# A change to a kernel

A Trainium2 kernel in raw Bass. Each change is traced through the code before it is run; then its result is given, and at the end why.

## The inputs

From the reference program:

~~~python
D_MODEL = 1024
BATCH = 1
SEQ = 512
DEPTH = 2
D_FF = 2816
N_SUB = 3
W_A = D_MODEL // 2
W_B = D_MODEL // 2
H_A = 8
DH_A = W_A // H_A
G_B = 8
DG_B = W_B // G_B
CONV_A = 4
CONV_B = 31
LRU_C = 8.0
W_C = D_MODEL
H_C = 8
DH_C = W_C // H_C
CHUNK = 128
EPS = 1e-6
_first_inputs = first_inputs
_narrow_inputs = first_inputs
GRID_W = 64
CTX_LEN = 256
N_EVEN = (DEPTH + 1) // 2
N_ODD = DEPTH // 2
RWKV_HEAD = 64
RWKV_HEADS = (3 * D_MODEL // 4) // RWKV_HEAD
RWKV_W = RWKV_HEADS * RWKV_HEAD
LORA_W = 64
LORA_A = 64
FOUR_GROUPS = 4
FOUR_W = D_MODEL - RWKV_W
FOUR_GROUP_W = FOUR_W // FOUR_GROUPS
MIX_W = RWKV_W + FOUR_W
N_SHIFT = 3 * RWKV_W + 2 * LORA_W + 2 * LORA_A
EVEN_IN = N_SHIFT + RWKV_W + 2 * FOUR_W
RWKV_GN_EPS = 64e-5
RET_HEADS = 8
RET_HEAD = D_MODEL // RET_HEADS
RET_W = RET_HEADS * RET_HEAD
ODD_IN = 4 * RET_W
RET_CHUNK = 128
ROPE_BASE = 10000.0
_drawn_inputs = setup_inputs
def setup_inputs(seed=0):
    out = dict(first_inputs(seed))
    for name, value in second_inputs(seed + 1).items():
        if name != "x":
            out[name + "_2"] = value
    return out
def setup_inputs(seed=0):
    import zlib
    import numpy as np
    out = dict(_drawn_inputs(seed))
    spreads = {}
    factors = {'ev_w2_2': 7.648,
     'ev_a2_2': 4.03,
     'ev_r_k_2': 3.781,
     'ev_lnx_g_2': 11.574,
     'ev_lnx_b_2': 28.88,
     'norm_post_2': 2.675}
    for name, (base, spread) in spreads.items():
        noise = np.random.default_rng([zlib.crc32(name.encode()), seed]).standard_normal(out[name].shape)
        drawn = base * np.exp(spread * noise) if base else spread * noise
        out[name] = __import__('jax').numpy.asarray(drawn.astype(out[name].dtype))
    for name, factor in factors.items():
        out[name] = (out[name] * factor).astype(out[name].dtype)
    return out
~~~

## The kernel

This version passes the check below. Parts that the changes do not touch are left out, as marked.

~~~python
from contextlib import ExitStack, contextmanager
import numpy as np
import concourse.bass as bass
from concourse import mybir
F32 = mybir.dt.float32
F32R = mybir.dt.float32r
ALU = mybir.AluOpType
ACT = mybir.ActivationFunctionType
AX = mybir.AxisListType
P = 128
D = 1024
DB = D // P
SEQ = 512
CTX = 256
TOK = SEQ + CTX
# ... lines 16 to 22 left out
RW = 768
RB = RW // P
DECAY = float(np.exp(-0.5))
CH = 128
RAW = 4
# ... lines 28 to 97 left out
        same = (i[:, None] // (2 * n)) == (i[None, :] // (2 * n))
# ... lines 99 to 112 left out
    time = []
# ... lines 114 to 212 left out
    S.early = {2: tiles[0:2], 3: tiles[2:4]}
def early_hi(act, K, S, base, c):
    n = base + c
    act.wait_ge(K.landed[n % RAW], 16 * (n // RAW + 1))
    act.activation(S.early[c][HI], K.raw[:, n % RAW], ACT.Copy).then_inc(K.hi_ready, 1)
def early_lo(pool, K, S, base, c):
    n = base + c
    pool.wait_ge(K.hi_ready, n + 1)
    pool.tensor_tensor(S.early[c][LO], K.raw[:, n % RAW], S.early[c][HI].bitcast(F32), ALU.subtract).then_inc(K.lo_ready, 1)
def split_all(pool, K, phase, tiles, ahead=0):
    for g, (seg, counts) in enumerate(zip(phase, tiles)):
        step = RAW // int(np.gcd(RAW, seg.per))
# ... lines 225 to 341 left out
def pre_act(act, K, S, mods, carried=False):
# ... lines 343 to 352 left out
def pre_dve(dve, K, S, mods, gain, banks, carried=False):
# ... lines 354 to 362 left out
    def low(b):
        dve.wait_ge(S.h_hi, b + 1)
        for sl, _, _, shift in mods:
            ins = dve.scalar_tensor_tensor(S.h[:, LO, b, sl], K.sq[:, b % 2, sl], shift[:, b:b + 1],
                                           S.h[:, HI, b, sl].bitcast(F32), ALU.add, ALU.subtract)
        ins.then_inc(S.h_ready, 1)
# ... lines 369 to 387 left out
def post_dve(dve, K, S, mods, gain, res, banks, after_pre=True, pre_count=None, before=None):
    width = width_of(mods)
    for n, (_, _, gate) in enumerate(mods):
# ... lines 391 to 415 left out
def post_pool(pool, K, S, mods, after_pre=True):
# ... lines 417 to 469 left out
def quick_pre_act(act, K, S, base, shift, update=True):
# ... lines 471 to 482 left out
def quick_pre_dve(dve, K, S, shift, update=True):
    def step(b):
# ... lines 485 to 501 left out
    def low(b):
        dve.wait_ge(S.h_hi, b + 1)
        dve.scalar_tensor_tensor(S.h[:, LO, b, :], S.tp[b % 2][:], shift[:, b:b + 1], S.h[:, HI, b, :].bitcast(F32),
                                 ALU.add, ALU.subtract).then_inc(S.h_ready, 1)
# ... lines 506 to 524 left out
def quick_pre_pool(pool, K, S, base, update=True):
# ... lines 526 to 560 left out
def border_dve(dve, K, S, index, gate, gain, res, bank_of, bank, before=None):
# ... lines 562 to 596 left out
    step = K.root_next[:]
# ... lines 598 to 619 left out
def quick_post_dve(dve, K, S, gate, gain, res, before=None):
# ... lines 621 to 686 left out
    for n, gate in enumerate(gates):
# ... lines 688 to 742 left out
        S = Names()
# ... lines 744 to 752 left out
        S.sb = lambda name, shape, dt=F32: K.sbuf(ctx, name, shape, dt)
        S.psum = lambda name, shape, dt=F32: K.psum(ctx, name, shape, dt)
# ... lines 755 to 805 left out
        S.rows_in = (K.pool_sem("rows_in0"), K.pool_sem("rows_in1"))
# ... lines 807 to 811 left out
        S.y = K.z
# ... lines 813 to 816 left out
        part = S.psum("ada_part", [P, 2, ADA_W])
# ... lines 818 to 928 left out
def ffn_phase(K, index, layer, sub, which, carry=True):
# ... lines 930 to 933 left out
    shift, scale, gate = (K.mod_cols(layer, sub, kind) for kind in range(3))
    tiles = (8, 8, FB - 16)
    with phase(K, *norm_names("post"), *SUB_SEMS, *BORDER_SEMS, "silu_ready", "prod_ready",
               "hid_hi", "hid_ready", "steps", "lam_z", split=False) as S:
        S.ada_part = S.psum("ada_part", [P, 2, ADA_W])
        S.ada_cols = K.sums
        S.tp = [S.psum(f"scaled{i}", [P, 512]) for i in range(2)]
# ... lines 941 to 945 left out
        S.h, S.y = K.h_first, K.z
        S.ssqz, S.cross = prod[:, 0, :], prod[:, 1, :]
        banks = [S.psum(f"acc{i}", [P, 512]) for i in range(3)] + [K.spare]
        down_bank = lambda n: banks[n % 4][:]
        S.side = S.ada_part.rearrange("p a b -> p (a b)")
        early_weights(S, hid[:, LO], FB - 8)
        update = index > 0
        with nc.Block() as block:
# ... lines 954 to 1010 left out
            def _(pe):
                done = 0
# ... lines 1013 to 1053 left out
            def _(dve):
                quick_pre_dve(dve, K, S, shift, update)
                done, base = 0, 0
# ... lines 1057 to 1097 left out
def out_pe(pe, K, S, seg, operand, banks_of, ready, done=0):
# ... lines 1099 to 1103 left out
def out_act(act, K, S, seg, banks_of, width, first_split, quick=None):
# ... lines 1105 to 1119 left out
def mixer_ab_phase(K, index, layer, sub):
# ... lines 1121 to 1123 left out
    shift, scale, gate = (K.mod_cols(layer, sub, kind) for kind in range(3))
# ... lines 1125 to 1128 left out
    with phase(K, *norm_names("post"), "scaled", "h_hi", "h_ready", "fac_ready", *BORDER_SEMS, "gate_ready", "v_ready", "ax_ready", "ag_ready",
# ... lines 1130 to 1146 left out
        S.h, ri, th, mf = K.h_first, K.r_i, K.tanh, K.m_full
        S.ssqz, S.cross = xc[:, 2, :], xc[:, 3, :]
        banks = [S.psum(f"acc{i}", [P, 512]) for i in range(3)] + [K.spare]
        S.tp = [S.psum(f"scaled{i}", [P, 512]) for i in range(2)]
# ... lines 1151 to 1155 left out
        S.side = stat[:]
# ... lines 1157 to 1159 left out
        with nc.Block() as block:
# ... lines 1161 to 1348 left out
            def _(dve):
# ... lines 1350 to 1353 left out
                done = 0
# ... lines 1355 to 1360 left out
                def conv_b(b, done, beside={}):
                    dve.wait_ge(S.v_ready, v_order.index(b) + 1)
                    for k in range(CONV_B):
# ... lines 1364 to 1366 left out
                        if k >= 2:
                            dve.wait_ge(S.conv_b, done - 1)
                            ins = dve.scalar_tensor_tensor(vc[:, b, :] if k == CONV_B - 2 else acc, src, col, acc,
                                                           ALU.mult, ALU.add)
                        else:
                            if done:
                                dve.wait_ge(S.conv_b, done)
# ... lines 1374 to 1379 left out
                    dve.wait_ge(S.conv_b, done)
# ... lines 1381 to 1396 left out
                done = conv_b(0, done, {8: lambda: gated(1)})
                done = conv_b(1, done)
                gated(2)
                deviation(0)
                dve.wait_ge(S.conv_b, done)
# ... lines 1402 to 1422 left out
                done = conv_b(2, done)
                dve.wait_ge(S.conv_b, done)
# ... lines 1425 to 1459 left out
def mixer_c_phase(K, index, layer, sub):
# ... lines 1461 to 1463 left out
    shift, scale, gate = (K.mod_cols(layer, sub, kind) for kind in range(3))
    NC = SEQ // CH
    with phase(K, *norm_names("post"), "scaled", "h_hi", "h_ready", "fac_ready", *BORDER_SEMS, "z_ready", "mean_ps", "mean", "mean_spread",
# ... lines 1467 to 1470 left out
        S.ws_in, S.mask_in = K.pool_sem("ws_in"), K.pool_sem("mask_in")
# ... lines 1472 to 1478 left out
        S.h = K.h_first
        S.ssqz, S.cross = mf[:, 0, :], mf[:, 1, :]
# ... lines 1481 to 1485 left out
        S.tp = [S.psum(f"scaled{i}", [P, 512]) for i in range(2)]
# ... lines 1487 to 1489 left out
        S.side = stat[:]
        early_weights(S, mo[:, LO], 0)
        out_banks = lambda n: [(banks[n % 2][:], LAT)]
        with nc.Block() as block:
# ... lines 1494 to 1634 left out
            def _(dve):
                quick_pre_dve(dve, K, S, shift)
                dve.wait_ge(S.mask_in, 32)
                low = mask.rearrange("p (a c) -> p a c", a=1).broadcast_to([P, 4, P])
                for h in range(2):
                    dve.wait_ge(S.ws_ps, h + 1)
                    dve.tensor_tensor(wst[:, 4 * h:4 * h + 4, :],
                                      mixp[h].rearrange("p (a c) -> p a c", a=4), low,
# ... lines 1643 to 1690 left out
                                 rows[:, t, :]).then_inc(S.stored, 16)
                sp.wait_ge(S.stored, 16 * NT)
LORA_BLOCKS = 2
SHIFT_BLOCKS = 3 * RB + LORA_BLOCKS
GATE_R, FOUR, GATE_F = SHIFT_BLOCKS, SHIFT_BLOCKS + RB, SHIFT_BLOCKS + RB + 2
# ... lines 1696 to 1703 stand in the diff
def gate_load(sp, K, c, parts, landed):
    sp.dma_start(K.raw[:, gate_slots(c)[1], parts, :], K.gate_source(GATES[c][0])[:, parts, :]).then_inc(landed, 16)
def gate_hi(act, K, c, parts, ready):
    hi, lo = gate_slots(c)
    act.activation(K.gate_w[:, hi, parts, :], K.raw[:, lo, parts, :], ACT.Copy).then_inc(ready, 1)
# ... lines 1709 to 1712 left out
def gate_tile(pe, K, c, k, outs):
    for p, (wp, ap) in enumerate(PASSES):
# ... lines 1715 to 1719 left out
def even_in_phase(K, index, layer):
    nc, A, u = K.nc, K.A, K.u
    (seg,) = K.weights.phases[index]
    pre_mods = [(sl, x, K.mod2_cols(layer, v, 1), K.mod2_cols(layer, v, 0))
                for v, (sl, x) in enumerate(((LAT, K.x), (CON, K.xc)))]
# ... lines 1725 to 1730 left out
        S.h = K.h
# ... lines 1732 to 1893 left out
SUBBLOCK = 32
def even_scan_phase(K):
    nc, A, u = K.nc, K.A, K.u
    NCH = TOK // CH
    ORDER = ((4, 5, 0, 1, 2, 3), (5, 4, 3, 2, 1, 0))
    SLOTS, N = 6, SUBBLOCK
    PAIRS, PARTS_M = NCH // 2, CH // N
    SIDES = (slice(0, 64), slice(64, 128))
    THREE = TOK // 2
    TOKENS = (slice(0, THREE), slice(THREE, TOK))
    HALVES = (SIDES, SIDES[::-1])
    PA, AA, DA, PS, AS, DS = 7, 6, 5, 4, 2, 3
    ROWS = 2 * NCH * 2 * PARTS_M
    FIRST_LOW = NCH * SLOTS - PAIRS
    HALF = ROWS // 2
    NG = len(GATES)
    GATES_DONE = 2 * (NG - 1)
    with phase(K, "tables", "cleared", "late_ready", "late_out", *(f"gate_in{i}" for i in range(4)), "gate_hi", "gate_lo", "gate_done", "pp", "pa", "pd", "pq", "omk", "lw", "low_ps", "low_copied", "low_out0",
# ... lines 1912 to 1933 left out
        U = []
        for d in range(2):
            U.append(Names(
# ... lines 1937 to 1940 left out
                wide=S.psum(f"chunk{d}", [P, 2, 512]), low=S.psum(f"state{d}", [P, 512]),
# ... lines 1942 to 1952 left out
        prep_bank = S.psum("prep", [P, 2, 512])
        late_ps = lambda n: K.first_gate if n == 0 else [(U[n % 2].wide[:, 0, :], LAT), (U[n % 2].wide[:, 1, 0:CTX], CON)]
        both = [(prep_bank[:, 0, :], LAT), (prep_bank[:, 1, 0:CTX], CON)]
# ... lines 1956 to 1960 left out
        def total(b, k, signals, extra=0):
            return b * (NCH * signals) + (k * signals + extra)
        def prep(engine, c, name):
            return c * len(PREP[engine]) + ((PREP if c > 1 else PREP_FIRST)[engine].index(name) + 1)
        gate_in = (S.gate_in0, S.gate_in1, S.gate_in2, S.gate_in3)
# ... lines 1966 to 1979 stand in the diff
                        n = SLOTS * k + slot
                        if b + 1 < RB:
# ... lines 1982 to 1987 stand in the diff
                                low(b + 2, n - FIRST_LOW)
                    step(b, k, between)
        def following(b, k):
            if k + 1 < NCH:
                return b, k + 1
            return (b + 1, 0) if b + 1 < RB else None
        with nc.Block() as block:
            @block.sync
            def _(sp):
                sp.dma_start(strict, A["strict"].rearrange("p (i j) -> p i j", i=N)).then_inc(S.tables, 16)
                sp.dma_start(masks[:], A["masks"].rearrange("m s t -> s m t")).then_inc(S.tables, 16)
                def gate(g):
                    if g >= 6:
                        sp.wait_ge(S.gate_done, g - 5)
                    gate_load(sp, K, *half(g), gate_in[g % 4])
                def load(b):
                    for d in range(2):
                        for w, name in enumerate(("ev_w2_2", "ev_a2_2")):
                            sp.dma_start(lw[64 * d:64 * d + 64, w, :],
                                         A[name][0, d][:, at(b * P, P)]).then_inc(S.lw, 16)
                def send(c, d, gates=()):
                    for n in range(PAIRS):
                        pair = d * PAIRS + n
                        sp.wait_ge(S.low_copied, c * (2 * PAIRS) + (pair + 1))
# ... lines 2012 to 2015 left out
                def gather(c, d):
                    for pair in range(d * PAIRS, d * PAIRS + PAIRS):
                        sp.wait_ge(low_out[pair % 4], c * (32 if pair % 4 < 2 else 16) + (32 if pair >= 4 else 16))
                    sp.dma_start(inst_of(c)[HALF * d:HALF * d + HALF], diagonal(K.low_dram[d])).then_inc(S.low_in, 16)
                def scatter(c):
                    sp.wait_ge(S.solved, c + 1)
                    if c:
                        for V in U:
                            for landed in V.image_in:
                                sp.wait_ge(landed, c * (NCH // 2) * 32)
# ... lines 2026 to 2037 left out
                def images(c, k):
                    for d in range(2):
                        V = U[d]
# ... lines 2041 to 2045 left out
                def late():
                    sp.wait_ge(S.pd, prep("dve", RB - 1, "bonus"))
                    sp.wait_ge(S.late_out, 16 * NG)
                    for first, row, n in ((RB, FOUR_ROW, 4), (0, GATE_ROWS[0], 4), (4, GATE_ROWS[4], 2)):
                        sp.dma_start(u[:, row:row + n, :],
                                     K.late_dram[first:first + n].rearrange("n p t -> p n t")).then_inc(S.late_in, 16)
                    sp.dma_start(K.feat[:], A["dft_feat"]).then_inc(S.late_in, 16)
# ... lines 2053 to 2055 left out
                sp.wait_ge(S.pp, prep("pe", 0, "rate1"))
# ... lines 2057 to 2066 left out
                sp.wait_ge(S.gate_done, GATES_DONE)
# ... lines 2068 to 2071 left out
                sp.wait_ge(S.pp, prep("pe", 1, "rate1"))
                load(2)
                def exchange(c):
                    if c < RB:
# ... lines 2076 to 2078 left out
                    if c < RB:
# ... lines 2080 to 2082 left out
                for b in range(RB):
                    if b == 4:
                        late()
                    for k in range(3, NCH):
                        images(b, k)
                    if b + 3 < RB:
                        sp.wait_ge(S.pp, prep("pe", b + 2, "rate1"))
                        load(b + 3)
                    if b + 1 < RB:
# ... lines 2092 to 2098 left out
            def _(pool):
                def invert(c):
                    inst = inst_of(c)
                    base = c * (2 * N - 2)
                    pool.wait_ge(S.low_in, c * 32 + 32)
                    pool.memset(inst.rearrange("p i j -> p (i j)")[:, 0:N * N:N + 1], 1.0).then_inc(S.solving, 2)
                    for n in range(1, N - 1):
                        rows, way, shape = slice(n + 1, N), slice(0, n), [ROWS, N - 1 - n, n]
                        part = outer[0:ROWS, 0:(N - 1 - n) * n].rearrange("p (i c) -> p i c", c=n)
                        pool.wait_ge(S.solving, base + 2 * n)
                        pool.tensor_tensor(part, inst[:, rows, n:n + 1].broadcast_to(shape),
                                           inst[:, n:n + 1, way].broadcast_to(shape), ALU.mult).then_inc(S.solving, 1)
                        pool.wait_ge(S.solving, base + 2 * n + 1)
                        pool.tensor_tensor(inst[:, rows, way], inst[:, rows, way], part, ALU.add).then_inc(S.solving, 1)
                    pool.wait_ge(S.solving, base + 2 * N - 2)
                    pool.sem_inc(S.solved, 1)
                def prepare(c, split=lambda name: None):
                    def op(name, out, a, b, alu, *waits):
                        split(name)
                        for engine, what in waits:
                            pool.wait_ge({"act": S.pa, "dve": S.pd, "pool": S.pq}[engine], prep(engine, c, what))
                        pool.tensor_tensor(out, a, b, alu).then_inc(S.pq, 1)
                    O = B[c % 3]
                    q, rate = O.q, O.rate
                    reads = u[:, c:c + 1, :].rearrange("p a t -> p (a t)")
                    op("kk", kk, kk, tmp, ALU.mult, ("dve", "inv"))
                    op("ksum", tmp, O.kt[0], O.kt[1], ALU.add, ("dve", "k1"), ("pool", "kk"))
                    for d in range(2):
                        op(f"bkk{d}", rate[d], rate[d], kk, ALU.mult, ("dve", f"kt{d}"), ("pool", "kk"))
                        op(f"b{d}", rate[d], rate[d], wi[d], ALU.mult, ("act", f"wi{d}"), ("pool", f"bkk{d}"))
                        op(f"q{d}", q[d], q[d], kk, ALU.mult, ("act", f"q{d}"))
                        if d == (c < 2):
                            for e in range(2):
                                op(f"r{e}", O.cs[e], O.cs[e], reads, ALU.mult, ("act", f"last{e}"))
                    for d in range(2):
                        op(f"kw{d}", O.kt[d], O.kt[d], wi[d], ALU.mult, ("pool", "ksum"))
                def gate(g):
                    pool.wait_ge(S.gate_hi, g - 3)
                    gate_lo(pool, K, *half(g), S.gate_lo)
                def split(name):
                    for g in {"kk": (4, 5, 6, 7), "b0": (8,), "q0": (9,), "b1": (10,), "r0": (11,), "r1": (12,), "kw1": (13,)}.get(name, ()):
                        gate(g)
# ... lines 2141 to 2154 stand in the diff
                    if c + 1 < RB:
                        prepare(c + 1)
            @block.tensor
            def _(pe):
                def prepare(c, n):
                    def product(lhs, src, *waits):
                        for sem, value in waits:
                            pe.wait_ge(sem, value)
                        for ps, sl in both:
                            mm = pe.matmul(ps, lhs, src(sl), start=True, stop=True)
                        mm.then_inc(S.pp, 1)
                    def lora(w, t, *waits):
                        for sem, value in waits:
                            pe.wait_ge(sem, value)
                        for d, rows in enumerate(SIDES):
                            mm = pe.matmul(prep_bank[:, d, 0:THREE], lw[rows, w, :], u[rows, 3 * RB + w, TOKENS[t]],
                                           start=True, stop=True)
                        mm.then_inc(S.pp, 1)
                    act = lambda name: (S.pa, prep("act", c, name))
                    if n == 6:
                        product(K.bd64, lambda sl: tmp[:, sl], act("square"), *([(S.low_copied, c * 2 * PAIRS)] if c else []))
                    if n == 9:
                        lora(0, 0, (S.lw, c * 64 + 64), act("root"))
                    if n == 11:
                        lora(0, 1, act("decay0"))
                    if n == 13:
                        lora(1, 0, act("decay1"))
                    if n == 15:
# ... lines 2183 to 2189 stand in the diff
                    if n % PAIRS == 0:
# ... lines 2191 to 2197 stand in the diff
                    for j in range(2):
                        way = cols(d, 2 * (n % PAIRS) + j)
                        for h in range(2):
                            hp = slice(64 * h, 64 * h + 64)
                            x, y = O.q[d][hp, way], O.rate[d][hp, way]
                            lhs, rhs = (x, y) if d == 0 else (y, x)
                            mm = pe.matmul(prep_bank[:, h, j * P:(j + 1) * P], lhs, rhs, start=True, stop=True)
                    mm.then_inc(S.low_ps, 1)
                def chunk_parts(where):
                    c, k = where
                    O, buf = B[c % 3], k % 2
                    def triangle(d, keys):
                        V, (early, late), way = U[d], HALVES[d], cols(d, k)
                        within = lambda part: slice(way.start + part.start, way.start + part.stop)
                        for own, seen in ((early, slice(0, P)), (late, late)):
# ... lines 2213 to 2217 left out
                    def take(d):
                        V = U[d]
# ... lines 2220 to 2222 left out
                    def tokens(d):
                        V, way = U[d], cols(d, k)
                        pe.transpose(V.wide[:, 0, 2 * P:3 * P], u[:, c + 2 * RB, way], K.ident)
                        pe.transpose(V.wide[:, 0, 3 * P:4 * P], O.kt[d][:, way], K.ident)
                        pe.transpose(V.wide[:, 1, 2 * P:3 * P], O.rate[d][:, way], K.ident).then_inc(V.pa, 1)
                    def keys(d):
                        V = U[d]
                        pe.wait_ge(V.da, total(c, k, DA, 1))
                        triangle(d, O.kt[d]).then_inc(V.pa, 1)
                    def cross(d):
                        V = U[d]
                        pe.wait_ge(V.da, total(c, k, DA, 2))
                        pe.wait_ge(V.image_in[k % 2], (c * (NCH // 2) + k // 2 + 1) * 32)
# ... lines 2236 to 2240 left out
                    def join(d):
                        V = U[d]
# ... lines 2243 to 2248 left out
                    def turn(d):
                        V, (early, late) = U[d], HALVES[d]
# ... lines 2251 to 2256 left out
                        for h in range(2):
                            mm = pe.matmul(V.wide[late, 0, h * 64:h * 64 + 64], V.bq[early, h, late], V.x[early, h, :],
                                           start=True, stop=True)
                        mm.then_inc(V.pa, 1)
                    def close(d):
                        V, (early, late) = U[d], HALVES[d]
                        pe.wait_ge(V.aa, total(c, k, AA, 5))
                        pe.wait_ge(V.da, total(c, k, DA, 5))
                        for h in range(2):
                            mm = pe.matmul(V.wide[early, 1, h * 64:h * 64 + 64], V.y[late, h, :], V.t[late, buf, h, late],
# ... lines 2267 to 2269 left out
                def state_parts(b, k):
# ... lines 2271 to 2294 left out
                    def read(d):
                        V, way = U[d], cols(d, k)
                        pe.wait_ge(V.ac, total(b, k, AS, 2))
                        out = V.low[:, 2 * P:3 * P]
# ... lines 2299 to 2308 left out
                    def write(d):
                        V = U[d]
                        out = V.low[:, 3 * P:3 * P + 64]
# ... lines 2312 to 2319 left out
                def ready(c):
                    pe.wait_ge(S.pq, prep("pool", c, "kw1"))
                    pe.wait_ge(S.pd, prep("dve", c, "bonus"))
                def begin():
                    ready(0)
                    pe.wait_ge(S.cleared, 2)
                    pe.wait_ge(S.late_ready, NG)
# ... lines 2327 to 2329 left out
                def step(b, k, between):
# ... lines 2331 to 2334 left out
                    if nxt and k + 1 == NCH:
# ... lines 2336 to 2356 left out
                    write(0)
                    turn(0)
                    turn(1)
                    write(1)
                    between(4)
                    close(0)
# ... lines 2363 to 2369 stand in the diff
                    for k in range(DB):
                        place = DB * (c - 1) + k
                        if place in first_places:
                            prepare(0, first_places[place])
                        if place in second_places:
                            prepare(1, second_places[place])
                        if 33 <= place < 33 + 2 * PAIRS:
                            low(0, place - 33)
# ... lines 2378 to 2380 left out
                        if k % 4 == 3:
                            mm.then_inc(S.gate_done, 1)
                blocks(prepare, lambda c, n: None, low, begin, step, 16)
            @block.scalar
            def _(act):
                def prepare(c, n):
                    O = B[c % 3]
                    def col(name, d):
                        return K.pcol(name, 2 * RB)[:, at(c + d * RB, 1)]
                    def op(out, src, func, *waits, **scaling):
                        for sem, value in waits:
                            act.wait_ge(sem, value)
                        if src is None:
                            for ps, sl in both:
                                ins = act.activation(out[:, sl], ps, func, **scaling)
                        else:
                            ins = act.activation(out, src, func, **scaling)
                        ins.then_inc(S.pa, 1)
                    pe = lambda name: (S.pp, prep("pe", c, name))
                    dve = lambda name: (S.pd, prep("dve", c, name))
                    pool = lambda name: (S.pq, prep("pool", c, name))
                    def gate(out, name, bias, t):
                        act.wait_ge(*pe(name))
                        for d in range(2):
                            ins = act.activation(out[d][:, TOKENS[t]], prep_bank[:, d, 0:THREE], ACT.Sigmoid, bias=col(bias, d))
                        ins.then_inc(S.pa, 1)
                    def power(out, src, sign, *waits):
                        op(out, src, ACT.Exp, *waits, scale=sign * DECAY)
                    if n == 4:
                        op(tmp, kk, ACT.Square, dve("kk"))
                    if n == 8 and c:
                        act.activation(warm[:], K.ones[:, 0:1], ACT.Sigmoid)
                    if n == 7:
                        op(tmp, None, ACT.Sqrt, pe("norm"))
                    for d in range(2):
                        if n == 10 + 2 * d:
                            gate(O.q, f"decay{d}", "w0", d)
                        if n == 14 + 2 * d:
                            gate(O.rate, f"rate{d}", "a0", d)
                        if n == 17 + d:
                            power(wi[d], O.cs[d], 1, dve(f"sum{d}"))
                        if n == 24 + d:
                            power(O.q[d], O.q[d], -1, dve(f"before{d}"))
                        if n == 28:
                            act.wait_ge(S.pa, prep("act", c, f"w{d}"))
                            t = 0 if d else CH - 1
                            act.activation(O.wlast[:, d, :], O.cs[d].rearrange("p (c t) -> p c t", t=CH)[:, :, t],
                                           ACT.Copy).then_inc(S.pa, 1)
                        if n == 26 + d:
                            power(O.cs[d], O.cs[d], -1, (S.pa, prep("act", c, f"wi{d}")))
                def first_low(n):
# ... lines 2432 to 2434 left out
                    act.activation(low_half(0)[n % 4], prep_bank[:, :, 0:2 * P].rearrange("p h (k s) -> p k h s", k=2),
                                   ACT.Copy).then_inc(S.low_copied, 1)
                def invert(c, n):
                    early = 2 * N // 3
                    places = (25, 27) if c == RB - 1 else (20, 23)
                    if c and n == places[0]:
                        act.wait_ge(S.solving, c * (2 * N - 2) + 2 * early)
                        act.activation(inst_t_of(c)[:, :, 0:early], inst_of(c)[:, 0:early].rearrange("p i j -> p j i"), ACT.Copy)
                    if n == (places[1] if c else 17):
                        act.wait_ge(S.solved, c + 1)
                        last = slice(early if c else 0, N)
                        act.activation(inst_t_of(c)[:, :, last], inst_of(c)[:, last].rearrange("p i j -> p j i"),
                                       ACT.Copy).then_inc(S.turned, 1)
                def chunk_parts(where):
                    c, k = where
                    buf = k % 2
                    def take(d):
                        V = U[d]
# ... lines 2453 to 2457 left out
                    def turn(d):
                        V, (early, late) = U[d], HALVES[d]
                        act.wait_ge(V.pa, total(c, k, PA, 5))
                        act.activation(V.t[late, buf, :, late], V.wide[late, 1, 0:P].rearrange("p (h t) -> p h t", h=2),
                                       ACT.Copy).then_inc(V.aa, 1)
                        act.wait_ge(V.pa, total(c, k, PA, 6))
                        act.activation(V.y[late], V.wide[late, 0, 0:P].rearrange("p (h t) -> p h t", h=2),
                                       ACT.Copy).then_inc(V.aa, 1)
                    def close(d):
                        V, (early, late) = U[d], HALVES[d]
                        act.wait_ge(V.pa, total(c, k, PA, 7))
                        act.activation(V.t[early, buf, :, late], V.wide[early, 1, 0:P].rearrange("p (h t) -> p h t", h=2),
                                       ACT.Copy, scale=-1.0).then_inc(V.aa, 1)
                    return take, turn, close
                def state_parts(b, k):
                    def right(d):
                        V = U[d]
                        act.wait_ge(V.ps, total(b, k, PS, 1))
                        act.activation(V.rhs[:], V.low[:, 0:P], ACT.Copy).then_inc(V.ac, 1)
                    def solve(d):
                        V = U[d]
                        act.wait_ge(V.ps, total(b, k, PS, 2))
                        act.activation(V.sa[:], V.low[:, P:2 * P], ACT.Copy, scale=-1.0).then_inc(V.ac, 1)
                    return right, solve
                def begin():
# ... lines 2483 to 2488 stand in the diff
                    right, solve = state_parts(b, k)
                    take(0)
                    take(1)
                    right(0)
                    right(1)
# ... lines 2494 to 2505 left out
                def late(c):
                    if c:
                        act.wait_ge(S.gate_done, 2 * c)
                        act.wait_ge(S.late_out, 16 * c)
                    func = ACT.Copy if LATE_FOUR <= GATES[c][1] < LATE_GATE_F else ACT.Silu
                    for ps, sl in late_ps(c):
                        ins = act.activation(K.late[:, sl], ps, func)
                    ins.then_inc(S.late_ready, 1)
                    act.wait_ge(S.late_ready, c + 1)
                    act.dma_start(K.late_dram[GATES[c][1]], K.late[:]).then_inc(S.late_out, 16)
                def gate(g):
                    act.wait_ge(gate_in[g % 4], 16 * (g // 4))
                    gate_hi(act, K, *half(g), S.gate_hi)
                def part(c, lo, hi):
                    for n in range(lo, hi):
                        prepare(c, n)
                part(0, 0, 5)
                late(0)
# ... lines 2524 to 2526 left out
                late(1)
# ... lines 2528 to 2531 left out
                late(2)
# ... lines 2533 to 2536 left out
                late(3)
                gate(10)
                part(0, 26, NCH * SLOTS)
                gate(11)
                late(4)
                gate(12)
                for n in range(2 * PAIRS):
                    if n == 3:
                        gate(13)
# ... lines 2546 to 2568 stand in the diff
                dve.memset(K.carry[:], 1.0).then_inc(S.omk, 1)
                dve.wait_ge(S.omk, 2)
                dve.memset(K.carry[:, 0:2 * CH:CH], 0.0).then_inc(S.omk, 1)
                dve.wait_ge(S.omk, 3)
                def prepare(c, n):
                    O = B[c % 3]
                    row = lambda m: u[:, at(c + m * RB, 1), :].rearrange("p a t -> p (a t)")
                    col = lambda name: K.pcol(name, RB)[:, at(c, 1)]
                    act = lambda name: dve.wait_ge(S.pa, prep("act", c, name))
                    own = lambda name: dve.wait_ge(S.pd, prep("dve", c, name))
                    def done(ins):
                        ins.then_inc(S.pd, 1)
                    def sums(d, t):
# ... lines 2582 to 2588 left out
                        if t:
                            done(ins)
                    if n == 3:
                        if c:
                            dve.wait_ge(S.pq, c * len(PREP["pool"]))
                            dve.wait_ge(S.pd, prep("dve", c - 1, "bonus"))
                        done(dve.tensor_scalar(kk, row(1), col("k_k"), None, ALU.mult))
                    if n == 9:
                        act("root")
                        done(dve.tensor_scalar(tmp, tmp, 1e-12, None, ALU.max))
                    places = (9, 10, 11, 19, 21, 22) if c > 1 else range(9, 15)
                    if n in places:
# ... lines 2601 to 2604 left out
                        if part == NCH - 1:
                            done(inverse)
                    if 11 <= n < 15:
                        sums((n - 11) % 2, (n - 11) // 2)
                    for d in range(2):
                        if n == 16 + d:
# ... lines 2611 to 2613 left out
                            done(dve.tensor_scalar(O.kt[d], O.rate[d], col("k_a"), omk[:, at(c, 1)], ALU.mult, ALU.add))
                        if n == 18 + d:
                            own(f"kt{d}")
                            done(dve.tensor_tensor(O.kt[d], O.kt[d], row(1), ALU.mult))
                        if n == 20 + 2 * d:
                            own(f"sum{d}")
                            done(dve.tensor_tensor(O.q[d], O.cs[d], O.q[d], ALU.subtract))
                    if n == 28:
                        dve.wait_ge(S.pq, prep("pool", c, "ksum"))
                        done(dve.scalar_tensor_tensor(tmp, tmp, col("r_k"), row(0), ALU.mult, ALU.mult))
                    if n == 32:
                        dve.wait_ge(S.pq, prep("pool", c, "r1"))
                        dve.wait_ge(S.pp, prep("pe", c, "bonus"))
                        for ps, sl in both:
                            ins = dve.tensor_tensor(u[:, at(c, 1), sl], ps.rearrange("p (a t) -> p a t", a=1),
                                                    u[:, at(c + 2 * RB, 1), sl], ALU.mult)
                        done(ins)
                def chunk_parts(where):
                    c, k = where
                    buf = k % 2
                    def take(d):
                        V = U[d]
# ... lines 2636 to 2660 left out
                def add(b, k, d):
# ... lines 2662 to 2672 left out
                    dve.tensor_tensor(oc, oc, V.low[:, 2 * P:3 * P], ALU.add).then_inc(V.ds, 1)
# ... lines 2674 to 2677 left out
                def begin():
# ... lines 2679 to 2683 left out
                def step(b, k, between):
                    nxt = following(b, k)
                    take, keys, cross, join, turn = chunk_parts(nxt) if nxt else (lambda d: None,) * 5
                    if k == 0:
                        if b:
                            for d in range(2):
                                dve.wait_ge(U[d].ds, total(b, 0, DS))
                        dve.wait_ge(S.pd, prep("dve", b, "bonus"))
# ... lines 2692 to 2709 left out
                def low(c, n):
                    if c == 1 and not n:
                        dve.wait_ge(S.tables, 64)
                        dve.tensor_scalar(below[:], masks[:, 2, :], -1.0, None, ALU.mult).then_inc(S.omk, 1)
                        dve.wait_ge(S.omk, 4)
                    dve.wait_ge(S.low_ps, c * (2 * PAIRS) + (n + 1))
                    if n >= 4:
                        dve.wait_ge(low_out[n % 4], c * 32 + 16)
                    elif n == 0:
                        dve.wait_ge(S.inverse_out, c * 64)
                    block = below.rearrange("p (a s) -> p a s", a=1).broadcast_to([P, 4, P])
                    dve.tensor_tensor(low_half(c)[n % 4], prep_bank[:, :, 0:2 * P].rearrange("p h (k s) -> p k h s", k=2),
                                      block.rearrange("p (k h) s -> p k h s", k=2), ALU.mult).then_inc(S.low_copied, 1)
                def invert(c, n):
                    if c or n != 6:
                        return
                    inst = inst_of(0)
                    dve.wait_ge(S.tables, 32)
                    dve.wait_ge(S.low_in, 32)
                    dve.tensor_tensor(inst, inst, strict, ALU.mult).then_inc(S.solving, 1)
                    dve.wait_ge(S.solving, 1)
                    dve.memset(inst.rearrange("p i j -> p (i j)")[:, 0:N * N:N + 1], 1.0).then_inc(S.solving, 1)
                    for m in range(1, N - 1):
                        rows, way, shape = slice(m + 1, N), slice(0, m), [ROWS, N - 1 - m, m]
                        part = outer[0:ROWS, 0:(N - 1 - m) * m].rearrange("p (i c) -> p i c", c=m)
                        dve.wait_ge(S.solving, 2 * m)
                        dve.tensor_tensor(part, inst[:, rows, m:m + 1].broadcast_to(shape),
                                          inst[:, m:m + 1, way].broadcast_to(shape), ALU.mult).then_inc(S.solving, 1)
                        dve.wait_ge(S.solving, 2 * m + 1)
                        add = dve.tensor_tensor(inst[:, rows, way], inst[:, rows, way], part, ALU.add)
                        add.then_inc(S.solving, 1)
                    dve.wait_ge(S.solving, 2 * N - 2)
                    dve.sem_inc(S.solved, 1)
# ... lines 2743 to 2748 left out
def even_out_phase(K, index, layer):
# ... lines 2750 to 2753 left out
    with phase(K, *norm_names("post"), *SUB_SEMS, *CARRY_SEMS, "c_odd", "x_in", "tables", "zc_ps", "zc_ready", "gn_dev", "gn_const",
# ... lines 2755 to 2765 left out
        S.y = u
# ... lines 2767 to 2773 left out
        with nc.Block() as block:
# ... lines 2775 to 2789 left out
            def _(act):
# ... lines 2791 to 2823 left out
                for j in range(NF):
                    act.wait_ge(S.four_m, j + 1)
                    act.activation(mo[:, HI, RB + j, :], gate_f(j), ACT.Copy).then_inc(S.m_hi, 1)
# ... lines 2827 to 2906 left out
            def _(dve):
# ... lines 2908 to 2916 left out
                def low(j, src):
                    split_operand_dve(dve, S, j, src, mo[:, HI, j, :], mo[:, LO, j, :])
# ... lines 2919 to 2946 left out
def odd_phase(K, index, layer):
# ... lines 2948 to 2953 left out
    Q, KEY, V, G = range(4)
# ... lines 2955 to 2959 left out
    with phase(K, *norm_names("pre"), *norm_names("post"), *SUB_SEMS, "tables", "logits", "decay_tables", "lg", "steps",
# ... lines 2961 to 2968 left out
        S.y = S.sb("y", [P, DB, SEQ])
# ... lines 2970 to 2985 left out
        dist, pos, low, high = (tabs[:, a * P:b * P] for a, b in ((0, 1), (1, 3), (3, 4), (4, 5)))
# ... lines 2987 to 3497 left out
        W.add((1, [lambda i, j=j: odd(i + HEADS * j) for j in range(3)], None),
              (HEADS - 1, [*(lambda i, j=j: odd(i + (HEADS * j + 1)) for j in range(3)), lambda i: odd(i + HEADS * 3)], None),
              (1, [lambda i: odd(i + (HEADS * 4 - 1))], None), proj(A["od_w_out_2"][0], 0, DB))
# ... lines 3501 to 3547 left out
~~~

## The check

Each version is built for the chip and then run in the instruction-level simulator with its race detector on. The run must end, and the outputs must be finite and agree with the reference within bounds. A version can fail by a data race, a semaphore race, a deadlock, NaN or inf, wrong values, a read of memory that it has not written, or a refusal by the build. The simulator fills memory that was never written with NaN and refuses most reads of bytes that still belong to an earlier tile. The race detector takes semaphore waits and drains, with what follows from them, as order. Queue order serves between TensorE's matmuls and transposes, except in the row-tile case below; on another engine it does not order a compute instruction's write after an earlier compute instruction's read, whatever the distance. It also counts as data races, when nothing orders them, two engines on one PSUM bank and 32-partition quadrant, reads included; two matmuls from different row tiles of one tiling mode into one bank and quadrant; and two Pool instructions in which different Q7 cores both read or both write the same 16 partitions, the cores being counted from each operand's start partition. A wait on an engine's compute instruction covers its earlier compute instructions. Most reads of SBUF or PSUM bytes last written under another tensor's name are refused, padding included.

## Change 1, to the kernel above

~~~diff
--- before.py
+++ after.py
@@ -1696,8 +1696,8 @@
 EVEN_BLOCKS = GATE_F + 2
 PARTS = (LAT, CON)
 LATE_FOUR, LATE_GATE_F = RB, RB + 2
-GATES = [(FOUR, LATE_FOUR), (FOUR + 1, LATE_FOUR + 1), *((GATE_R + i, i) for i in range(RB)),
-         *((GATE_F + j, LATE_GATE_F + j) for j in range(2))]
+GATES = [(GATE_R, 0), (FOUR, LATE_FOUR), *((GATE_R + i, i) for i in range(1, RB)),
+         *((GATE_F + j, LATE_GATE_F + j) for j in range(2)), (FOUR + 1, LATE_FOUR + 1)]
 def gate_slots(c):
     hi = 2 * (1 - c % 2)
     return hi, hi + 1
@@ -1966,14 +1966,12 @@
         def half(g):
             return g // 2, slice(DB // 2 * (g % 2), DB // 2 * (g % 2) + DB // 2)
         def blocks(prepare, invert, low, begin, step, done=0):
-            for n in range(done, 23):
+            for n in range(done, 29):
                 invert(0, n)
                 prepare(1, n)
             begin()
-            for n in range(23, NCH * SLOTS):
-                prepare(1, n)
-                if n >= FIRST_LOW:
-                    low(1, n - FIRST_LOW)
+            for n in range(PAIRS):
+                low(1, n)
             for b in range(RB):
                 for k in range(NCH):
                     def between(slot, b=b, k=k):
@@ -1982,6 +1980,9 @@
                             if n < PAIRS:
                                 low(b + 1, n + PAIRS)
                             invert(b + 1, n)
+                        if b == 0 and n == PAIRS - 1:
+                            for m in range(29, NCH * SLOTS):
+                                prepare(1, m)
                         if b + 2 < RB:
                             prepare(b + 2, n)
                             if n >= FIRST_LOW:
@@ -2141,14 +2142,15 @@
                 prepare(0, split)
                 for g in range(14, 2 * NG):
                     gate(g)
-                pool.wait_ge(S.gate_done, GATES_DONE)
+                def clear(name):
+                    if name == "bkk0":
+                        pool.wait_ge(S.gate_done, GATES_DONE)
+                        pool.wait_ge(S.pq, prep("pool", 1, "ksum"))
+                        for n, (V, (early, late)) in enumerate(zip(U, HALVES)):
+                            pool.memset(V.t[late, :, :, early], 0.0).then_inc(S.cleared, 1)
+                            pool.wait_ge(S.cleared, n + 1)
                 pool.wait_ge(S.pq, len(PREP["pool"]))
-                for n, (V, (early, late)) in enumerate(zip(U, HALVES)):
-                    if n:
-                        pool.wait_ge(S.cleared, n)
-                    pool.memset(V.t[late, :, :, early], 0.0).then_inc(S.cleared, 1)
-                pool.wait_ge(S.cleared, 2)
-                prepare(1)
+                prepare(1, clear)
                 pool.wait_ge(S.tables, 64)
                 for c in range(1, RB):
                     invert(c)
@@ -2183,7 +2185,7 @@
                         lora(1, 1, act("rate0"))
                     if n == 30:
                         product(K.bd64, lambda sl: tmp[:, sl], act("rate1"), (S.pd, prep("dve", c, "rk")),
-                                *([] if c else [(S.low_copied, 2 * PAIRS)]))
+                                *([(S.low_copied, (c + 1) * 2 * PAIRS)] if c < 2 else []))
                 def low(c, n):
                     O = B[c % 3]
                     d = n // PAIRS
@@ -2191,7 +2193,7 @@
                         pe.wait_ge(S.pq, prep("pool", c, f"q{d}"))
                     if n:
                         pe.wait_ge(S.low_copied, c * (2 * PAIRS) + n)
-                    elif c:
+                    elif c > 1:
                         pe.wait_ge(S.pd, prep("dve", c, "bonus"))
                     else:
                         pe.wait_ge(S.pa, prep("act", c, "rate1"))
@@ -2363,7 +2365,7 @@
                     close(1)
                     between(5)
                 first_places = {3: 6, 7: 9, 10: 11, 12: 13, 14: 15, 40: 30}
-                second_places = {45: 6, 49: 9, 52: 11, 55: 13, 58: 15}
+                second_places = {46: 6, 51: 9, 55: 11, 59: 13, 63: 15}
                 for c in range(1, NG):
                     if c >= 2:
                         pe.wait_ge(S.late_ready, c - 1)
@@ -2483,6 +2485,7 @@
                     for part in chunk_parts((0, 0)):
                         part(0)
                         part(1)
+                    act.wait_ge(S.late_out, 16 * NG)
                 def step(b, k, between):
                     nxt = following(b, k)
                     take, turn, close = chunk_parts(nxt) if nxt else (lambda d: None,) * 3
@@ -2546,23 +2549,23 @@
                     first_low(n)
                 late(5)
                 gate(14)
-                part(1, 0, 5)
+                part(1, 0, 8)
                 gate(15)
-                part(1, 5, 8)
+                late(6)
                 gate(16)
-                late(6)
+                part(1, 8, 11)
                 gate(17)
-                part(1, 8, 11)
-                gate(18)
                 part(1, 11, 13)
                 late(7)
+                gate(18)
+                part(1, 13, 15)
                 gate(19)
-                part(1, 13, 17)
+                part(1, 15, 17)
+                invert(0, 17)
                 late(8)
-                invert(0, 17)
+                part(1, 17, 19)
                 late(9)
-                act.wait_ge(S.late_out, 16 * NG)
-                blocks(prepare, lambda c, n: invert(c, n) if c or n != 17 else None, lambda c, n: None, begin, step, 17)
+                blocks(prepare, lambda c, n: invert(c, n) if c or n != 17 else None, lambda c, n: None, begin, step, 19)
             @block.vector
             def _(dve):
                 dve.tensor_scalar(omk[:], K.pcol("k_a", RB), -1.0, 1.0, ALU.mult, ALU.add).then_inc(S.omk, 1)
~~~

### Trace

1. Hunks in order.
   - `GATES` is permuted: GATE_R first, FOUR second, FOUR+1 last. It still has 10 entries over the same (block, row) pairs.
   - `blocks` runs prepare(1) to 28 before `begin`, then low(1, 0..2). Places 29..35 move into `between` at b=0, n=2.
   - Pool moves the V.t memsets behind ksum of c=1.
   - The PE bonus product for c=1 now waits on `low_copied` 12, and low(1, 0) waits on rate1 instead of bonus.
   - `second_places` becomes 46, 51, 55, 59, 63.
   - The Act wait on `late_out` moves to the end of `begin`.
   - Act reorders late, gate and part, and its `done` becomes 19.

2. GATES. `K.late_dram[GATES[c][1]]` is written for rows 0..9 once each, and `late()` loads rows 6..9, 0..3 and 4..5 after `late_out` 160. `func` goes by row, so c=0 (row 0) gets Silu, while c=1 (row 6) and c=9 (row 7) get Copy. That agrees with the block each entry names. The first-gate matmul of the even-in phase is left out. The printed `gate_load` reaches its weights through `GATES[c][0]`, so nothing printed disagrees.

3. Constants. NCH=6, SLOTS=6, PAIRS=3, FIRST_LOW=33, NG=10, GATES_DONE=18. Which prepare(1) places are in 29..35? On PE only n==30, on DVE only n==32, and on Act none (the last is 28). All are still run once: Act's list covers 0..18 and `blocks` takes 19..28. PE has 6, 9, 11, 13 and 15 by place, then 16..28 empty, then 30.

4. Can prep_bank be overwritten while it is read? The PE order for c=1 is rate1 product, low(1, 0..5), bonus product. Low(1, 0) waits `S.pa` at rate1, the Act reader of the preceding product. Low(1, n) waits `low_copied` 6+n, covering each earlier DVE copy. The bonus product waits `(c + 1) * 2 * PAIRS` = 12, after the sixth copy. DVE bonus at n=32 waits the product. The next bank write is prepare(2, 6), which waits act("square"), itself behind DVE kk of c=2, which waits bonus of c=1. For c=2, low waits bonus(2) under `elif c > 1`. For c=0 the product waits 6, as before. The bank is ordered throughout.

5. Counting semaphore `low_copied`: increments 1..6 come from Act, 7..12 from DVE. Can DVE increment before Act is done? DVE's seventh waits `low_ps` 7, which PE issues after its prepare(1, 6) wait on `low_copied` 6. The increments stay ordered.

6. Can the new between block hang? At b=0, k=0, slot 2 PE and DVE run low(1, 5), then prepare(1, 29..35), then prepare(2, 2). PE's product needs rk (DVE n=28, before begin), rate1 and low_copied 12. DVE low(1, 5) precedes n=32 on its own queue and needs `low_ps` 12, issued by PE before the product. It also needs `low_out[1]` 48, from the sync send of pair 1 of c=1. The exchange lines are left out, but low(1, 0..2) still precede step(0, 0) and DVE already had this wait in this slot. DVE n=32 also needs pool r1(1), whose inputs are Act n<=28, all before begin. `ready(1)` is taken only at k+1==NCH, later. No cycle.

7. Gate preamble as one chain. PE at gate c needs `late_ready` c-1, halves 2c and 2c+1, and its places.
   - Act late(5), gate(14), then part(1, 0, 8): n=7 needs place 46, in gate 6 (halves 12, 13 are present, late(4) done). Place 46 needs square at n=4, already issued.
   - gate(15); late(6) needs gate_done 12, reached at place 47. gate(16) needs the sync load behind gate_done 11.
   - part(1, 8, 11): n=10 needs place 51; gate 7 needs late(5) and half 14. Both are earlier.
   - gate(17); n=12 needs place 55, which waits decay0 and half 15. late(7) needs gate_done 14, at place 55.
   - gate(18) load waits 13. n=14 needs place 59: decay1, late(6), half 16. gate(19) load waits 14.
   - n=16 needs place 63: rate0, half 17. late(8) needs 16, at place 63. late(9) needs 18, at place 71: late(7), halves 18 and 19.
   Each need is earlier in its queue, so this part advances.

8. invert(0, 17) now precedes late(8). It waits `solved` 1, from DVE invert(0, 6), which waits `low_in` 32. If the sync queue gathers only after gate(19), that needs gate_done 14 at place 55, whose Act inputs are kk, norm and decay0. None of these lies behind DVE invert, because kk is n=3. Act n=17 and 18 wait sum0 and sum1 of DVE, n 11..14, fed by decay0 and decay1. No cycle.

9. Does wi get overwritten early by Act n=17, 18? Pool of c=0 read wi up to kw1. DVE kk(1) waited `S.pq` for all of pool c=0, and sum follows kk on DVE, so the Act wait on sum carries that order.

10. Pool memsets. `clear("bkk0")` waits gate_done 18 and ksum of c=1, does each memset and waits `cleared` 1, then 2. Pool neighbours are thus waited on both sides. Does ksum depend on PE begin, which waits `cleared` 2? ksum needs DVE k1 and pool kk, both before DVE begin. Gates 14..19 on pool precede prepare(1) and need only Act gates. DVE n=28 needs only ksum. gate_done 18 needs nothing of pool after gate(19). It closes, and V.t is still zeroed before any triangle because PE begin waits 2.

11. Gate weights: half g overwrites half g-4, whose completion counts g-5; `sp.wait_ge(S.gate_done, g - 5)` stands. For g=19 that is 14, the end of half 15. The overwrite is covered.

12. late_ps banks: late(8) reads U[0].wide and late(9) U[1].wide. PE begin waits `late_ready` 10 before chunk matmuls. The bank collision does not arise.

13. The Act `late_out` wait now follows the parts of chunk (0, 0). K.late itself is written only by `late`, which waits 16*c. Would Act's early chunk outputs share bytes with K.late? The allocation is left out; nothing printed joins them. `late()` on sync has its own wait of 160 before reading DRAM.

14. Counts `pp`, `pd`, `pq`, `pa` depend on issue order. PE issues bonus(1) before norm(2), DVE issues bonus(1) before kk(2), and pool order is unchanged. The numbers match the prep tables.

15. Weighing: no step ended in a fault. The riskiest new access is the late bonus product into prep_bank while the low(1, 5) copy reads it; `low_copied` 12 closes it, and DVE's own order makes it reachable. The remaining doubts are the unseen placement of K.late and the unseen sync sequence. The forecast is that the version passes.

Verdict before the run: it passes the check (chance of passing: 83 in 100).

### Result

The version passed the check. It also gave the right result on a Trainium2 chip.

## Why change 1 passed

A near version failed with a data race:

~~~text
RaceCondition: Serialization hazard (Pool instruction with Q7 core 4 writing SBUF partitions 64-79 then Pool instruction with Q7 core 0 writing SBUF partitions 64-79): the earlier instruction is Pool instruction #448 and engine Pool is only synchronized with Pool instructions through #447 when the current instruction issues; two Q7 cores both reading, or both writing, the same 16 SBUF partitions at the same time can corrupt data and hang the Pool engine (seen on trn2 hardware). Make the Pool engine wait for the earlier instruction's completion before it issues the current one.
Earlier instruction:
[cut]
~~~

From that version to this one:

~~~diff
--- before.py
+++ after.py
@@ -2146,6 +2146,8 @@
                     if name == "bkk0":
                         pool.wait_ge(S.gate_done, GATES_DONE)
-                        for V, (early, late) in zip(U, HALVES):
+                        pool.wait_ge(S.pq, prep("pool", 1, "ksum"))
+                        for n, (V, (early, late)) in enumerate(zip(U, HALVES)):
                             pool.memset(V.t[late, :, :, early], 0.0).then_inc(S.cleared, 1)
+                            pool.wait_ge(S.cleared, n + 1)
                 pool.wait_ge(S.pq, len(PREP["pool"]))
                 prepare(1, clear)
~~~

The change moves the two `pool.memset(V.t[late, :, :, early], 0.0)` from before `prepare(1)` to between `ksum` and `bkk0`, among full-width Pool ops. `HALVES = (SIDES, SIDES[::-1])` makes `late` partitions 64–127 for `U[0]` and 0–63 for `U[1]`. The rule, a settled fact that the message applies, is that Q7 cores count from the operand's start partition. In `ksum`, starting at 0, core 4 writes 64–79. In the first memset, starting at 64, core 0 writes them. The bytes differ, but the 16 partitions are shared.

`pool.wait_ge(S.pq, prep("pool", 1, "ksum"))` orders that pair. The near version lacks it. Its message names core 4, then core 0, both writing 64–79, with Pool synchronized only through #447 when #448 is the earlier instruction. Instruction #448 is likely `ksum`.

After the first memset, `pool.wait_ge(S.cleared, n + 1)` holds back the next Pool instructions, including `bkk0`, whose core 4 writes 64–79 again. The near version lacks this wait too, but its run stopped at the first pair, so removing this wait alone is not run. `S.cleared` still reaches 2 before PE's `begin` passes.

The trace in hindsight. Step 10 decided it: it lists the wait on `ksum`, each memset, and `cleared` 1 then 2, and finds the neighbours waited on both sides. It does not give the reason, core 4 against core 0 on partitions 64–79, and step 15 ranks the `prep_bank` product as riskiest instead. Recounted: `low_copied` 12, `low_out[1]` 48, `gate_done` 14 for half 15 and 18 at place 71. Steps 2, 6, 8 and 13 lean on left-out lines (first gate product, sync exchange and gather order, placement of `K.late`). The passing run settles those doubts for this version in the simulator, and the right chip result fits it.

To carry over. When a Pool instruction on a partition sub-range is moved among full-width Pool instructions, count the Q7 cores from each operand's start partition and check for a completion wait before it and after it, even where the bytes differ.
